# A change to a kernel

A Trainium2 kernel in raw Bass. Each change is traced through the code before it is run; then its result is given, and at the end why.

## The inputs

From the reference program:

~~~python
D_MODEL = 1024
BATCH = 1
SEQ = 1024
DEPTH = 1
DEC_BATCH = 8
DEC_SEQ = 8
PAST_LEN = 8192
PAGE_SIZE = 128
D_PLE = 256
A_HEADS = 8
A_HEAD_DIM = 64
A_WIDTH = A_HEADS * A_HEAD_DIM
DECAY_LORA = 64
AAA_LORA = 64
GATE_LORA = 128
GN_EPS_RWKV = 64e-5
B_HEADS = 4
B_QK_DIM = 64
B_V_DIM = 128
B_QK_WIDTH = B_HEADS * B_QK_DIM
B_WIDTH = B_HEADS * B_V_DIM
RET_CHUNK = 128
ROPE_BASE = 10000.0
GN_EPS = 1e-5
MIX_WIDTH = A_WIDTH + B_WIDTH
SHIFT_WIDTH = 3 * A_WIDTH + DECAY_LORA + AAA_LORA + GATE_LORA
IN_WIDTH = SHIFT_WIDTH + 2 * B_QK_WIDTH + 2 * B_WIDTH
N_GROUPS = 4
EXPERTS_PER_GROUP = 4
N_EXPERTS = N_GROUPS * EXPERTS_PER_GROUP
D_EXPERT = 256
TOP_K_INNER = 2
DEEPNORM_ALPHA = (2 * DEPTH) ** 0.25
DEEPNORM_BETA = (8 * DEPTH) ** -0.25
LN_EPS = 1e-5
kernel_name = "hybrid_rwkv7_retention_hmoe_step"
~~~

The reference program's inputs, by name, type and shape:

~~~text
x_prompt: float32 [1, 1024, 1024]
x_sample: float32 [8, 8, 1024]
p_prompt: float32 [1, 1, 1024, 256]
p_sample: float32 [1, 8, 8, 256]
state_wkv: float32 [1, 8, 8, 64, 64]
state_shift: float32 [1, 8, 1024]
state_ret: float32 [1, 8, 4, 64, 128]
w_in: float32 [1, 1024, 3328]
mu_shift: float32 [1, 1792]
w_decay_up: float32 [1, 64, 512]
decay_base: float32 [1, 512]
w_aaa_up: float32 [1, 64, 512]
aaa_base: float32 [1, 512]
w_gate_up: float32 [1, 128, 512]
k_k: float32 [1, 512]
k_a: float32 [1, 512]
r_k: float32 [1, 8, 64]
lnx_g: float32 [1, 8, 64]
lnx_b: float32 [1, 8, 64]
ret_gn_g: float32 [1, 4, 128]
ret_gn_b: float32 [1, 4, 128]
w_out: float32 [1, 1024, 1024]
ln1_g: float32 [1, 1024]
ln1_b: float32 [1, 1024]
router_coarse_w: float32 [1, 1024, 4]
router_coarse_b: float32 [1, 4]
router_fine_w: float32 [1, 1024, 16]
router_fine_b: float32 [1, 16]
expert_w1: float32 [1, 16, 1024, 256]
expert_w3: float32 [1, 16, 1024, 256]
expert_w2: float32 [1, 16, 256, 1024]
ln2_g: float32 [1, 1024]
ln2_b: float32 [1, 1024]
w_ple: float32 [1, 256, 1024]
w_ple_gate: float32 [1, 1024, 1024]
ple_norm_g: float32 [1, 1024]
~~~

## The kernel

This version passes the check below. Parts that the changes do not touch are left out, as marked.

~~~python
from contextlib import ExitStack
import numpy as np
import concourse.bass as bass
from concourse import mybir
F32 = mybir.dt.float32
F16 = mybir.dt.float16
U32 = mybir.dt.uint32
I32 = mybir.dt.int32
ALU = mybir.AluOpType
ACT = mybir.ActivationFunctionType
AX = mybir.AxisListType.X
P = 128
D = 1024
KD = D // P
SEQ = 1024
DB, DS = 8, 8
PAST = 8192
D_PLE = 256
HA, NA = 8, 64
WA = HA * NA
HB, NK, NV = 4, 64, 128
# ... lines 22 to 30 left out
NT = SEQ // P
TILES = NT + 1
TS = DB * DS
ROWS = TILES * P
SAMPLE0 = 1 + SEQ
LEVELS = 7
LEVELS_S = 3
MASKED = 5
# ... lines 39 to 44 left out
MC_GRAM, MC_D, MC_M0, MC_LVL, MC_CDEC, MC_BLK, MC_N = 0, 512, 1024, 1152, 1152 + 7 * 128, 1152 + 7 * 128 + 2, 1152 + 7 * 128 + 10
# ... lines 46 to 53 left out
def shape_constants():
# ... lines 55 to 80 left out
    mc = np.zeros((2, P, MC_N), np.float32)
# ... lines 82 to 113 left out
    def __init__(self, nc, ctx, name, per, by=1, primed=False):
        self.sem = ctx.enter_context(nc.semaphore(name)) if ctx is not None else nc.alloc_semaphore(name)
        self.per, self.by, self.primed = per, by, primed
# ... lines 117 to 119 left out
    def at(self, t, j=None):
        return (t * self.per + (self.per if j is None else j) + (1 if self.primed else 0)) * self.by
def split_hi(act, hi, x, scale):
    return act.activation(hi, x, ACT.Copy, scale=scale)
def split_lo(dve, lo, x, scale, hi):
    return dve.scalar_tensor_tensor(lo, x, scale, hi, ALU.mult, ALU.subtract)
def project(nc, soft, x_all, w_mixed, w_plain, mu, proj, sorted_h, load_next):
    nb = 6
    per = 2 * TILES
# ... lines 129 to 132 left out
    with ExitStack() as ctx:
        def sb(name, shape, dt=F32):
            return ctx.enter_context(nc.sbuf_tensor("pj_" + name, shape, dt))
        def sem(name):
            return ctx.enter_context(nc.semaphore("pj_" + name))
# ... lines 138 to 143 left out
        bank = [ctx.enter_context(nc.psum_tensor(f"pj_ps{b}", [P, 512], F32)) for b in range(nb)]
# ... lines 145 to 161 left out
        with nc.Block() as block:
            @block.sync
            def _(sp):
# ... lines 165 to 173 left out
                def store(i, q, mixed):
                    b = q % nb
                    rows = proj[P * (q % TILES):P * (q % TILES) + P]
# ... lines 177 to 199 left out
            def _(pe):
                def two_slices(i, mixed):
                    width, s0 = wide[mixed], 0 if mixed else MIXED
                    for q in range(per):
# ... lines 204 to 213 left out
                        for k in range(KD):
                            if m == 0 and k % kp == 0:
                                pe.wait_ge(w_lo, (s0 + 2 * i + u) * pieces + k // kp + 1)
                            for n, (x, y) in enumerate(((xh, wh_m), (xh, wl_m), (xl, wh_m))):
                                mm = nc.tensor.matmul(bank[b][:, 0:width], x[:, m, k], packed(y, u, mixed)[:, k], start=(k == 0 and n == 0), stop=(k == KD - 1 and n == 2))
# ... lines 219 to 296 left out
class MixerConstants:
    def __init__(self, nc, ctx):
        def sb(name, shape):
            return ctx.enter_context(nc.sbuf_tensor("mx_" + name, shape, F32))
# ... lines 301 to 303 left out
        self.mc, self.mcs = sb("mc", [P, MC_N]), sb("mcs", [P, MC_N])
        self.ident = sb("ident", [P, P])
# ... lines 306 to 312 left out
def mixer(nc, const, proj, fconst, s0T_d, r0_d, yT_d, wkv_p, ret_p, wkv_s, ret_s):
    signals = []
    with ExitStack() as ctx:
        def sb(name, shape):
            return ctx.enter_context(nc.sbuf_tensor("mx_" + name, shape, F32))
        def two(name, shape):
            return [sb(f"{name}{u}", shape) for u in range(2)]
        def sig(name, per, by=1, primed=False):
            signals.append(Signal(nc, None, "mx_" + name, per, by, primed))
            return signals[-1]
        vec, wlo, wga, mc, mcs, ident = const.vec, const.wlo, const.wga, const.mc, const.mcs, const.ident
        halves = sb("halves", [P, 8])
        one = sb("one", [P, 1])
# ... lines 326 to 342 left out
        em = two("em", [P, HA // 2, DB])
# ... lines 344 to 349 left out
        arT = sb("arT", [P, HA // 2, 2, P])
        bT = sb("bT", [P, HA // 2, P])
        kT = sb("kT", [P, HA // 2, P])
        qT = sb("qT", [P, 4, P])
        kTr = sb("kTr", [P, 2, P])
        G = sb("G", [P, HA, 4, P])
        scT = sb("scT", [P, HB, P])
        ET_all, M_all, MT_all, X_all = (sb(n, [P, HA, P]) for n in ("ET", "M", "MT", "X"))
        ET, M, MT, X = ([z[:, 4 * g:4 * g + 4] for g in range(2)] for z in (ET_all, M_all, MT_all, X_all))
        X6 = X[1].rearrange("p a (c d) -> p (a c) d", d=64)
        wsb = sb("wsb", [P, HA, NA])
        usb = sb("usb", [P, HA, NA])
        S = sb("S", [P, HA // 2, NA])
        S0 = sb("S0", [P, HA // 2, 2, NA])
# ... lines 364 to 375 left out
        r0 = sb("r0", [P, DB, 2, NV])
        wTs = sb("wTs", [64, 2, 4, 2, TS])
        oTs = sb("oTs", [P, 2, 2, TS])
        B = [ctx.enter_context(nc.psum_tensor(f"mx_ps{b}", [P, 512], F32)) for b in range(8)]
# ... lines 380 to 397 left out
        gram_d = sig("gram_d", HA)
        sc_d = sig("sc_d", 2)
        s0_d = sig("s0_d", 2)
        m0_d = sig("m0_d", 4)
        m_d = sig("m_d", 2 * MASKED)
        mt_d = sig("mt_d", 2 * MASKED + 1)
        state_d = sig("state_d", 7, primed=True)
        ya_d = sig("ya_d", 11, primed=True)
        yb_d = sig("yb_d", 9)
        lora_a = sig("lora_a", 2)
        loraT_a = sig("loraT_a", 1)
        tz_a = sig("tz_a", 2)
        gate_a = sig("gate_a", 1)
# ... lines 411 to 416 stand in the diff
        sil_a = sig("sil_a", 1)
        sq_a = sig("sq_a", 2)
        yT_a = sig("yT_a", 2, primed=True)
        rn_g = sig("rn_g", 1)
        mt0_g = sig("mt0_g", 4)
        et_g = sig("et_g", 2 * MASKED)
        rs_g = sig("rs_g", 2)
        sil1_g = sig("sil1_g", 1)
        sil_g = sig("sil_g", 1)
        loraT_p = sig("loraT_p", 1)
# ... lines 427 to 432 stand in the diff
        x_p = sig("x_p", 2 * MASKED + 1)
        m_p = sig("m_p", 2 * MASKED)
# ... lines 435 to 447 left out
        sw_p = sig("sw_p", 1)
        sw_a = sig("sw_a", 4)
# ... lines 450 to 460 left out
        def later(t, n):
            return not isinstance(t, int) or t >= n
        @block.sync
        def _(sp):
            def load(t, u, k, sample=False):
                if later(t, 2):
                    sp.wait_ge(ya_d.sem, ya_d.at(t - 2, 4))
                    sp.nop(nofuse=True)
                sp.wait_ge(mix_d.sem, mix_d.at(t, 0))
                if sample:
                    rows = proj[SAMPLE0:SAMPLE0 + DB * (DS + 1)].rearrange("(b t) c -> b t c", b=DB)
                    sp.dma_start(sh[u][0:TS, :], rows[:, 1:, 0:SHIFT_W]).then_inc(rwkv_in[u].sem, 16)
                    sp.dma_start(past[0:TS, :], rows[:, :DS, IN_W:]).then_inc(rwkv_in[u].sem, 16)
                    sp.dma_start(curB[u][0:TS, :], rows[:, 1:, SHIFT_W:IN_W]).then_inc(ret_in[u].sem, 16)
# ... lines 475 to 480 left out
            def store(t):
                sp.wait_ge(yT_a.sem, yT_a.at(t))
# ... lines 483 to 486 left out
            sp.dma_start(r0[:], r0_d).then_inc(s0T_in.sem, 16)
# ... lines 488 to 495 left out
            sp.wait_ge(state_d.sem, state_d.at(NT - 1))
            sp.dma_start(wkv_p, S[:]).then_inc(st_out.sem, 16)
# ... lines 498 to 501 left out
            sp.dma_start(ret_s, r0[:]).then_inc(st_out.sem, 16)
# ... lines 503 to 508 left out
        def _(pe):
            mm = nc.tensor.matmul
# ... lines 511 to 516 stand in the diff
                nc.tensor.transpose(B[0][:, P:2 * P], sh[u][:, 3 * WA + P:3 * WA + 2 * P], ident[:]).then_inc(loraT_p.sem, 1)
            def f_z(t, u):
                pe.wait_ge(loraT_a.sem, loraT_a.at(t))
                mm(B[1][:], loraT[0:64, 0:P], wlo[0:64, :], start=True, stop=True).then_inc(z_p.sem, 1)
                mm(B[0][:], loraT[64:128, 0:P], wlo[64:128, :], start=True, stop=True).then_inc(z_p.sem, 1)
                pe.wait_ge(z_d.sem, z_d.at(t, 1))
                mm(B[1][:], loraT[:, P:2 * P], wga[:], start=True, stop=True).then_inc(z_p.sem, 1)
            def f_cum(t, u):
                pe.wait_ge(lwa_d.sem, lwa_d.at(t, 1))
                mm(B[0][:], fc[u][:, FC_TI:FC_TI + P], lw[:], start=True, stop=True).then_inc(cum_p.sem, 1)
                pe.wait_ge(gate_a.sem, gate_a.at(t))
                mm(B[1][:], fc[u][:, FC_TE:FC_TE + P], lw[:], start=True, stop=True).then_inc(cum_p.sem, 1)
                pe.wait_ge(exp_a.sem, exp_a.at(t, 2))
                for q in range(HA // 2):
                    m = mm(B[0][:, q * DB:(q + 1) * DB], lw[:, q * P:(q + 1) * P], fc[u][:, FC_SEL:FC_SEL + DB], start=True, stop=True)
                m.then_inc(cum_p.sem, 1)
            def turn(t, u):
                srcs = [(e2, scaled_d, 4), (bt[u], scaled_d, 1), (e1, scaled_d, 3), (kt[u], scaled_d, 2)]
                for n, (src, s, j) in enumerate(srcs):
                    pe.wait_ge(s.sem, s.at(t, j))
                    if n >= 2:
                        pe.wait_ge(turn_a.sem, turn_a.at(t, n - 1))
# ... lines 539 to 544 stand in the diff
                    src = rot[:, q * P:(q + 1) * P] if q < 2 else qh[:, (q - 2) * P:(q - 1) * P]
                    m = nc.tensor.transpose(B[2][:, q * P:(q + 1) * P], src, ident[:])
                m.then_inc(turn_p.sem, 1)
                pe.wait_ge(turn_a.sem, turn_a.at(t, 4))
# ... lines 549 to 602 stand in the diff
                        for h in range(4):
                            m = mm(B[4 + g][:, h * P:(h + 1) * P], MT[g][:, h], X[g][:, h], start=True, stop=True)
                        m.then_inc(m_p.sem, 1)
# ... lines 606 to 618 stand in the diff
                nc.tensor.nop(nofuse=True)
                for h in range(HA):
                    m = mm(B[6][lo, 64 * h:64 * h + 64], X6[hi, h], MT_all[hi, h, hi], start=True, stop=True)
                m.then_inc(mt_p.sem, 1)
            def chunk(t, u, i, sample, last):
                n = TS if sample else P
                vA, vB = sh[u], curB[u]
                pe.wait_ge(mt_d.sem, mt_d.at(t, 2 * last if sample else None))
                if not sample:
                    pe.wait_ge(state_d.sem, state_d.at(t, 0))
# ... lines 629 to 637 left out
                if not sample:
# ... lines 639 to 642 left out
                    pe.wait_ge(s0_d.sem, s0_d.at(t))
                pe.wait_ge(x_a.sem, x_a.at(t, 2 * last if sample else None))
                for h in range(HA):
                    q, r = h // 2, slice(64 * (h % 2), 64 * (h % 2) + 64)
                    o = B[2][0:n, h * NA:(h + 1) * NA]
                    if sample:
                        mm(o, wTs[0:64, h % 2, q, 0], ident[0:64, 0:64], start=True, stop=False)
                    elif h % 2 == 0:
                        mm(B[2][:, h * NA:(h + 2) * NA], arT[:, q, 0], S0[:, q], start=True, stop=False)
                    m = mm(o, G[0:n, h, 2, 0:n], vA[0:n, 2 * WA + h * NA:2 * WA + (h + 1) * NA], start=False, stop=sample or h % 2 == 1)
                m.then_inc(w_p.sem, 1)
                if later(t, 1):
# ... lines 655 to 661 stand in the diff
                if sample:
                    token_sums(vblk_d, vnew_p, kt[u], rv_spread, (0, 1))
                pe.wait_ge(u_a.sem, u_a.at(t))
                pe.wait_ge(m_d.sem, m_d.at(t, 2 * last - 2 if sample else None))
                if not sample:
                    for q in range(HA // 2):
                        cols, val = slice(q * P, (q + 1) * P), slice(2 * WA + q * P, 2 * WA + (q + 1) * P)
                        mm(B[5][:, cols], bt[u][:, cols], usb[:, 2 * q:2 * q + 2], start=True, stop=False)
                        m = mm(B[5][:, cols], kt[u][:, cols], vA[:, val], start=False, stop=True)
                    m.then_inc(ds_p.sem, 1)
                for h in range(HA):
                    q, r = h // 2, slice(64 * (h % 2), 64 * (h % 2) + 64)
                    o = B[4][0:n, h * NA:(h + 1) * NA]
                    if sample:
                        mm(o, wTs[0:64, h % 2, q, 1], ident[0:64, 0:64], start=True, stop=False)
                    elif h % 2 == 0:
                        mm(B[4][:, h * NA:(h + 2) * NA], arT[:, q, 1], S0[:, q], start=True, stop=False)
                    mm(o, G[0:n, h, 1, 0:n], usb[0:n, h], start=False, stop=False)
                    m = mm(o, G[0:n, h, 3, 0:n], vA[0:n, 2 * WA + h * NA:2 * WA + (h + 1) * NA], start=False, stop=sample or h % 2 == 1)
# ... lines 681 to 707 stand in the diff
                        pe.wait_ge(rnew_d.sem, 2 * n + q - 1)
                    for o in range(2):
                        h = 2 * q + o
                        m = mm(B[q][64 * o:64 * o + 64, :], kh[0][0:TS, h * NK:(h + 1) * NK], rv_spread[4 * n + h], start=True, stop=True)
# ... lines 712 to 721 left out
            def turn_y(t, n):
                s, b = ((yb_d, 1), (ya_d, 0))[n]
                if n == 0:
                    pe.wait_ge(exp_a.sem, exp_a.at(NT if later(t, NT - 1) and isinstance(t, int) else t + 2))
                pe.wait_ge(s.sem, s.at(t))
                pe.wait_ge(yT_a.sem, yT_a.at(t, 0))
                for q in range(4):
                    src = y[:, 8 * b + 2 * q:8 * b + 2 * q + 2].rearrange("p h d -> p (h d)")
                    m = nc.tensor.transpose(B[b][:, q * P:(q + 1) * P], src, ident[:])
                m.then_inc(yT_p.sem, 1)
            def start():
                const.wait(pe)
                pe.wait_ge(ret_in[0].sem, 32)
                f_loraT(0, 0)
                f_z(0, 0)
# ... lines 737 to 743 stand in the diff
                f_loraT(t + 1, 1 - u)
                level(t, 4)
                f_z(t + 1, 1 - u)
                level(t, 5)
                level6(t)
                pe.wait_ge(ret_in[1 - u].sem, (i + 1 + u) * 32)
                f_cum(t + 1, 1 - u)
# ... lines 751 to 760 stand in the diff
                token_sums(vblk_d, vnew_p, kt[0], rv_spread, (2, 3))
                token_sums(ublk_d, unew_p, bt[0], u_spread, range(4), vsum_d)
# ... lines 763 to 766 left out
        def _(act):
            fn = nc.scalar.activation
            cp = nc.scalar.copy
# ... lines 770 to 777 left out
            def f_loraT(t):
                act.wait_ge(loraT_p.sem, loraT_p.at(t))
                cp(loraT[:], B[0][:, 0:2 * P]).then_inc(loraT_a.sem, 1)
# ... lines 781 to 785 left out
            def f_gate(t, u):
                act.wait_ge(z_p.sem, z_p.at(t, 3))
                if later(t, 2):
                    act.wait_ge(ya_d.sem, ya_d.at(t - 2))
                cp(gate[u][:], B[1][:]).then_inc(gate_a.sem, 1)
            def f_exp(t, u):
                act.wait_ge(cum_p.sem, cum_p.at(t, 1))
                fn(e1[:], B[0][:], ACT.Exp).then_inc(exp_a.sem, 1)
                act.wait_ge(kk_d.sem, kk_d.at(t, 2))
                fn(e3[:], B[0][:], ACT.Exp, scale=-1.0).then_inc(exp_a.sem, 1)
                act.wait_ge(cum_p.sem, cum_p.at(t, 2))
                fn(e2[:], B[1][:], ACT.Exp).then_inc(exp_a.sem, 1)
                act.wait_ge(cum_p.sem, cum_p.at(t, 3))
                fn(em[u][:], B[0][:, 0:HA // 2 * DB].rearrange("p (q b) -> p q b", b=DB), ACT.Exp).then_inc(exp_a.sem, 1)
            def turn(t):
                outs = [(arT[:, :, 0], 2, 512), (bT[:], 3, 512), (arT[:, :, 1], 2, 512), (kT[:], 3, 512), (qT[:], 2, 512), (kTr[:], 3, 256)]
# ... lines 802 to 807 stand in the diff
                    act.wait_ge(x_p.sem, x_p.at(t, n))
                    if j > 1:
                        act.wait_ge(mt_p.sem, mt_p.at(t, n - 2))
                    cp(X[g][:], B[2 + g][:].rearrange("p (h t) -> p h t", t=P)).then_inc(x_a.sem, 1)
            def level6(t):
# ... lines 813 to 826 stand in the diff
                fn(sg[:], curB[u][:, 1024:1536], ACT.Tanh, scale=0.5).then_inc(sil_a.sem, 1)
            def tail(t, u, n, sample):
                if not sample:
                    silu_in(t, u)
                act.wait_ge(w_p.sem, w_p.at(t))
                cp(wsb[0:n], B[2][0:n].rearrange("p (h d) -> p h d", h=HA)).then_inc(w_a.sem, 1)
                if sample:
# ... lines 834 to 837 left out
                cp(usb[0:n], B[3][0:n].rearrange("p (h d) -> p h d", h=HA)).then_inc(u_a.sem, 1)
                if later(t, 1):
                    turn_y(t - 1, 1)
                act.wait_ge(yb_d.sem, yb_d.at(t, 3))
                fn(sq[:], y[:, 8:16].rearrange("p h d -> p (h d)"), ACT.Square).then_inc(sq_a.sem, 1)
            def square_a(t):
                act.wait_ge(ya_d.sem, ya_d.at(t, 3))
                fn(t2[:], y[:, 0:8].rearrange("p h d -> p (h d)"), ACT.Square).then_inc(sq_a.sem, 1)
            def turn_y(t, n):
# ... lines 847 to 849 left out
                cp(yT[:, 4 - 4 * n:8 - 4 * n], B[1 - n][:].rearrange("p (k t) -> p k t", t=P)).then_inc(yT_a.sem, 1)
# ... lines 851 to 858 left out
            def body(t, u, i):
# ... lines 860 to 868 left out
                level(t, 4)
                f_z(t + 1, 1 - u)
                level(t, 5)
                f_gate(t + 1, 1 - u)
                level6(t)
                f_exp(t + 1, 1 - u)
# ... lines 875 to 883 stand in the diff
                square_a(NT)
                turn_y(NT, 0)
# ... lines 886 to 888 left out
        def _(dve):
# ... lines 890 to 916 left out
            def f_kk2(t, u):
                dve.wait_ge(rn_g.sem, rn_g.at(t))
                tt(heads(kk[:], HA), heads(kk[:], HA), over(rn[:], NA), ALU.mult).then_inc(kk_d.sem, 1)
# ... lines 920 to 922 left out
                if later(t, 2):
                    dve.wait_ge(ya_d.sem, ya_d.at(t - 2))
# ... lines 925 to 927 left out
            def f_scale(t, u):
                dve.wait_ge(exp_a.sem, exp_a.at(t, 2))
# ... lines 930 to 933 left out
                dve.wait_ge(exp_a.sem, exp_a.at(t, 3))
# ... lines 935 to 941 left out
            def f_rot(t, u, k):
# ... lines 943 to 946 left out
                sin = fc[u][:, FC_SIN:FC_SIN + 32].unsqueeze(1).broadcast_to([P, 16, 32])
# ... lines 948 to 952 left out
                tt(r4[:, :, 0], a4[:, :, 0], b4[:, :, 1], ALU.subtract).then_inc(rot_d.sem, 1)
                tt(r4[:, :, 1], b4[:, :, 0], a4[:, :, 1], ALU.add).then_inc(rot_d.sem, 1)
# ... lines 955 to 989 stand in the diff
                        tt(x, half(B[4 + g][:], 0), x, ALU.add).then_inc(m_d.sem, 1)
                    dve.wait_ge(mt_p.sem, mt_p.at(t, n))
                    x = half(MT[g].rearrange("p h t -> p (h t)"), 1)
                    tt(x, half(B[6 + g][:], 1), x, ALU.add).then_inc(mt_d.sem, 1)
            def level6(t):
                lo, hi = slice(0, 64), slice(64, P)
                dve.wait_ge(mt_p.sem, mt_p.at(t, 2 * MASKED + 1))
                nc.vector.tensor_copy(MT_all[lo, :, hi], B[6][lo].rearrange("p (h d) -> p h d", d=64)).then_inc(mt_d.sem, 1)
# ... lines 998 to 1016 left out
            def moments_a(t, u, sample):
                moments(ya_d, t, 0, HA, NA, (y_p, B[4]), yA)
                dve.wait_ge(sil_g.sem, sil_g.at(t))
                dve.wait_ge(bonus_d.sem, bonus_d.at(t if sample else t + 1))
                tt(heads(t1[:], HA), heads(sh[u][:, 2 * WA:3 * WA], HA), over(bonus[u][:], NA), ALU.mult).then_inc(ya_d.sem, 1)
            def tail(t, u, c):
                moments_b(t)
                dve.wait_ge(dr_p.sem, dr_p.at(t))
                for h in range(HB):
                    q, r = h // 2, slice(64 * (h % 2), 64 * (h % 2) + 64)
                    stt(R[r, q, h % 2], R[r, q, h % 2], c[r, MC_CDEC + q:MC_CDEC + q + 1], B[7][r, q * NV:(q + 1) * NV], ALU.mult, ALU.add).then_inc(state_d.sem, 1)
# ... lines 1028 to 1086 left out
            def v_sum(pairs):
                for j in pairs:
                    dve.wait_ge(vnew_p.sem, j + 1)
                    tt(s0T[:, :, j], B[(5, 7, 2, 3)[j]][:].rearrange("p (b d) -> p b d", b=DB), s0T[:, :, j], ALU.add).then_inc(vsum_d.sem, 1)
            def u_spreads():
                dve.wait_ge(u_a.sem, u_a.at(NT))
                dve.wait_ge(x_p.sem, x_p.at(NT, 2 * (LEVELS_S - 1)))
                dve.wait_ge(mt_p.sem, mt_p.at(NT, 2 * (LEVELS_S - 1)))
                head_spread(u_spread, lambda h: usb[0:TS, h], ublk_d)
            def u_sum(pairs):
                for j in pairs:
                    dve.wait_ge(unew_p.sem, j + 1)
                    st = s0T[:, :, j]
                    tt(st, B[(5, 7, 2, 3)[j]][:].rearrange("p (b d) -> p b d", b=DB), st, ALU.add).then_inc(usum_d.sem, 1)
                    dve.wait_ge(usum_d.sem, j + 1)
                    tt(st, st, over(em[0][:, j], NA), ALU.mult).then_inc(unew_d.sem, 1)
            def start():
                nc.vector.memset(S[:], 0.0).then_inc(s_zero.sem, 1)
                nc.vector.memset(R[:], 0.0).then_inc(s_zero.sem, 1)
                nc.vector.memset(S0[:], 0.0).then_inc(s_zero.sem, 1)
                dve.wait_ge(s_zero.sem, 3)
                state_d.prime(dve)
                ya_d.prime(dve)
# ... lines 1110 to 1114 left out
                f_lwa(0)
                f_kk2(0, 0)
# ... lines 1117 to 1138 stand in the diff
                f_rot(t + 1, 1 - u, i + u)
                f_scale(t + 1, 1 - u)
# ... lines 1141 to 1153 stand in the diff
                v_sum((0, 1))
                norms1b(NT)
# ... lines 1156 to 1165 left out
        def _(pool):
            tt = nc.gpsimd.tensor_tensor
            def f_rn(t):
                pool.wait_ge(kk_d.sem, kk_d.at(t, 3))
# ... lines 1170 to 1182 stand in the diff
                for g in range(2):
                    pool.wait_ge(x_p.sem, x_p.at(t, 2 * (j - 2) + g + 1))
                    mask_e(t, g, j, c)
            def tail(t, u):
                pool.wait_ge(sil_a.sem, sil_a.at(t))
                tt(sg[:], sg[:], one[:].broadcast_to([P, WA]), ALU.add).then_inc(sil1_g.sem, 1)
                pool.wait_ge(sil1_g.sem, sil1_g.at(t))
                tt(sg[:], sg[:], curB[u][:, 1024:1536], ALU.mult).then_inc(sil_g.sem, 1)
            def norms(t):
                pool.wait_ge(yb_d.sem, yb_d.at(t, 5))
                tt(rs[:, HA:], var[:, HA:], halves[:, 0:HB], ALU.pow).then_inc(rs_g.sem, 1)
                pool.wait_ge(ya_d.sem, ya_d.at(t, 6))
# ... lines 1195 to 1233 left out
def merge(nc, soft, x_rows, shift_p, shift_s, yT_d, w_out, w_router, vec2, ident_d, ident, halves, h_rows, h_dram, logits):
    pieces = 4
    kp = KD // pieces
    with ExitStack() as ctx:
        def sb(name, shape):
            return ctx.enter_context(nc.sbuf_tensor("mg_" + name, shape, F32))
        def half_precision(name, shape):
            return ctx.enter_context(nc.sbuf_tensor("mg_" + name, shape, F16))
        def two(name, shape):
            return [sb(f"{name}{u}", shape) for u in range(2)]
        def sig(name, per, by=1, primed=False):
            return Signal(nc, ctx, "mg_" + name, per, by, primed)
# ... lines 1246 to 1252 left out
        B = [ctx.enter_context(nc.psum_tensor(f"mg_ps{b}", [P, 512], F32)) for b in range(8)]
# ... lines 1254 to 1266 left out
        turn_a = sig("turn_a", 2, primed=True)
        router_p = sig("router_p", 1, primed=True)
        logit_d = sig("logit_d", 1, primed=True)
        with nc.Block() as block:
# ... lines 1271 to 1282 left out
            def _(sp):
# ... lines 1284 to 1290 left out
                last = x_rows[SAMPLE0:SAMPLE0 + DB * (DS + 1)].rearrange("(b t) c -> b t c", b=DB)[:, DS]
# ... lines 1292 to 1410 left out
def route(nc, soft, weights, logits, h_rows, rconst, slot_u, weight, tile_expert, sorted_h):
    n = TILES
    with ExitStack() as ctx:
        def sb(name, shape, dt=F32):
            return ctx.enter_context(nc.sbuf_tensor("rt_" + name, shape, dt))
# ... lines 1416 to 1421 left out
        O = sb("O", [P, n, NE])
# ... lines 1423 to 1434 left out
        exp_a = Signal(nc, ctx, "rt_exp_a", 1)
# ... lines 1436 to 1441 left out
        with nc.Block() as block:
# ... lines 1443 to 1454 left out
            def _(pe):
                pe.wait_ge(step.sem, O_READY)
                rows = O[:].rearrange("p n e -> p (n e)")
# ... lines 1458 to 1460 left out
            def _(pool):
                pool.wait_ge(slots_d.sem, 1)
                for t in range(n):
                    rows = P if t < NT else TS
# ... lines 1465 to 1540 left out
class ExpertWeights:
    ahead = 4
    early = 2
    def __init__(self, nc, ctx, w13_d, w2_d):
        def ring(name, shape):
            return [ctx.enter_context(nc.sbuf_tensor(f"ex_{name}{u}", shape, F32)) for u in range(self.ahead)]
# ... lines 1547 to 1557 left out
def experts(nc, weights, ident, tile_expert, sorted_h, sorted_y, const, w_ple, w_pgate, vec3):
# ... lines 1559 to 1563 left out
    with ExitStack() as ctx:
        def ring(n, name, shape):
            return [ctx.enter_context(nc.sbuf_tensor(f"ex_{name}{u}", shape, F32)) for u in range(n)]
        def sig(name, per, by=1, primed=False):
            return Signal(nc, ctx, "ex_" + name, per, by, primed)
# ... lines 1569 to 1571 left out
        B = [ctx.enter_context(nc.psum_tensor(f"ex_ps{b}", [P, 512], F32)) for b in range(7)]
# ... lines 1573 to 1575 left out
        turn_a = sig("turn_a", 2)
# ... lines 1577 to 1584 left out
        with nc.Block() as block:
# ... lines 1586 to 1629 left out
            def _(pe):
                mm = nc.tensor.matmul
# ... lines 1632 to 1735 left out
        self.hi = Signal(nc, ctx, "fi_w_hi", 1)
        self.lo = Signal(nc, ctx, "fi_w_lo", 1, primed=True)
# ... lines 1738 to 1763 left out
def finish(nc, soft, const, ident, halves, h_dram, slot_u, weight, sorted_y, pT_d, out_d):
    with ExitStack() as ctx:
        def sb(name, shape, dt=F32):
            return ctx.enter_context(nc.sbuf_tensor("fi_" + name, shape, dt))
        def two(name, shape, dt=F32):
            return [sb(f"{name}{u}", shape, dt) for u in range(2)]
        def sig(name, per, by=1, primed=False):
            return Signal(nc, ctx, "fi_" + name, per, by, primed)
# ... lines 1772 to 1791 left out
        turn_a, turn_d = sig("turn_a", 2), sig("turn_d", 2)
# ... lines 1793 to 1799 left out
        with nc.Block() as block:
# ... lines 1801 to 1807 left out
            def first(t):
                return isinstance(t, int) and t == 0
# ... lines 1810 to 1840 left out
            def _(pool):
                def gather(t, u):
                    rows = TS if t == NT else P
# ... lines 1844 to 1971 left out
def program(nc, a, o):
    proj = nc.dram_tensor("proj", (ROWS, PROJ_W), F32, kind="Internal").ap()
# ... lines 1974 to 1976 left out
    with ExitStack() as soft:
# ... lines 1978 to 1983 left out
        with ExitStack() as ctx:
# ... lines 1985 to 1987 left out
            ident = ctx.enter_context(nc.sbuf_tensor("ident", [P, P], F32))
# ... lines 1989 to 1998 left out
def layout(inputs):
    z = {n: np.asarray(a) for n, a in inputs.items()}
    out = {}
    rows = np.zeros((ROWS, D), np.float32)
# ... lines 2003 to 2052 left out
~~~

## The check

Each version is built for the chip and then run in the instruction-level simulator with its race detector on. The run must end, and the outputs must be finite and agree with the reference within bounds. A version can fail by a data race, a semaphore race, a deadlock, NaN or inf, wrong values, a read of memory that it has not written, or a refusal by the build. The simulator fills memory that was never written with NaN and refuses most reads of bytes that still belong to an earlier tile.

## Change 1, to the kernel above

~~~diff
--- before.py
+++ after.py
@@ -411,6 +411,7 @@
         kksq_a = sig("kksq_a", 1)
         exp_a = sig("exp_a", 4)
         turn_a = sig("turn_a", 6)
+        l_a = sig("l_a", 2)
         x_a = sig("x_a", 2 * MASKED + 1)
         w_a = sig("w_a", 1)
         u_a = sig("u_a", 1)
@@ -427,6 +428,7 @@
         z_p = sig("z_p", 3)
         cum_p = sig("cum_p", 3)
         turn_p = sig("turn_p", 6)
+        l_p = sig("l_p", 1)
         gram_p = sig("gram_p", HA)
         sc_p = sig("sc_p", 1)
         l0_p = sig("l0_p", 2)
@@ -511,6 +513,8 @@
             def f_loraT(t, u):
                 pe.wait_ge(lora_d.sem, lora_d.at(t))
                 pe.wait_ge(exp_a.sem, exp_a.at(t, 0))
+                if later(t, 1):
+                    pe.wait_ge(sc_d.sem, sc_d.at(t - 1))
                 if later(t, 2):
                     pe.wait_ge(yT_a.sem, yT_a.at(t - 3))
                 nc.tensor.transpose(B[0][:, 0:P], sh[u][:, 3 * WA:3 * WA + P], ident[:])
@@ -539,6 +543,16 @@
                     for q in range(4):
                         m = nc.tensor.transpose(B[2 + n % 2][:, q * P:(q + 1) * P], src[:, q * P:(q + 1) * P], ident[:])
                     m.then_inc(turn_p.sem, 1)
+                    if n == 1:
+                        lower(t)
+                if later(t, 1):
+                    pe.wait_ge(yb_d.sem, yb_d.at(t - 1, 3))
+                    pe.wait_ge(state_d.sem, state_d.at(t - 1, 4))
+                for g in range(2):
+                    pe.wait_ge(l_a.sem, l_a.at(t, g + 1))
+                    for h in range(4):
+                        m = nc.tensor.transpose(B[6 + g][:, h * P:(h + 1) * P], G[:, 2 * h + g, 0], ident[:])
+                    m.then_inc(l0_p.sem, 1)
                 pe.wait_ge(rot_d.sem, rot_d.at(t))
                 pe.wait_ge(turn_a.sem, turn_a.at(t, 3))
                 for q in range(4):
@@ -549,54 +563,54 @@
                 for q in range(2):
                     m = nc.tensor.transpose(B[3][:, q * P:(q + 1) * P], rot[:, (q + 2) * P:(q + 3) * P], ident[:])
                 m.then_inc(turn_p.sem, 1)
-            def grams(t):
-                pe.wait_ge(turn_a.sem, turn_a.at(t, 4))
-                pe.wait_ge(state_d.sem, state_d.at(t, 0))
-                if later(t, 1):
-                    pe.wait_ge(yb_d.sem, yb_d.at(t - 1, 3))
-                    pe.wait_ge(ya_d.sem, ya_d.at(t - 1, 3))
-                def turn_l(g):
-                    pe.wait_ge(gram_d.sem, gram_d.at(t, 4 * g + 4))
-                    if g == 0:
-                        pe.wait_ge(turn_a.sem, turn_a.at(t, 5))
-                    else:
-                        pe.wait_ge(turn_a.sem, turn_a.at(t, 6))
-                    for h in range(4):
-                        m = nc.tensor.transpose(B[2 + g][:, h * P:(h + 1) * P], G[:, 4 * g + h, 0], ident[:])
-                    m.then_inc(l0_p.sem, 1)
+            def lower(t):
+                pe.wait_ge(turn_a.sem, turn_a.at(t, 2))
+                pe.wait_ge(exp_a.sem, exp_a.at(t))
+                if later(t, 2):
+                    pe.wait_ge(yT_a.sem, yT_a.at(t - 2))
                 for h in range(HA):
                     q, r = h // 2, slice(64 * (h % 2), 64 * (h % 2) + 64)
-                    if h >= 2:
-                        pe.wait_ge(gram_d.sem, gram_d.at(t, h - 1))
-                    mm(B[4 + h % 2][:, 0:2 * P], bT[r, q], arT[r, q], start=True, stop=True)
-                    mm(B[4 + h % 2][:, 2 * P:], kT[r, q], arT[r, q], start=True, stop=True).then_inc(gram_p.sem, 1)
-                    if h == 5:
-                        turn_l(0)
+                    m = mm(B[h % 2][:, q * P:(q + 1) * P], bT[r, q], arT[r, q, 0], start=True, stop=True)
+                m.then_inc(l_p.sem, 1)
+            def grams(t, q):
+                if q == 0:
+                    pe.wait_ge(turn_a.sem, turn_a.at(t, 4))
+                    pe.wait_ge(l_a.sem, l_a.at(t))
+                else:
+                    pe.wait_ge(gram_d.sem, gram_d.at(t, 2 * q))
+                rows = (slice(0, 64), slice(64, P))
+                for o, r in enumerate(rows):
+                    mm(B[o][:, 0:P], bT[r, q], arT[r, q, 1], start=True, stop=True)
+                for o, r in enumerate(rows):
+                    mm(B[o][:, P:3 * P], kT[r, q], arT[r, q], start=True, stop=True).then_inc(gram_p.sem, 1)
+            def scores(t):
                 pe.wait_ge(turn_a.sem, turn_a.at(t, 6))
-                if isinstance(t, int) and t == NT:
-                    pe.wait_ge(sw_a.sem, 4)
-                for h in (0, 2, 1, 3):
+                pe.wait_ge(gram_d.sem, gram_d.at(t))
+                for h in range(HB):
                     q, r = h // 2, slice(64 * (h % 2), 64 * (h % 2) + 64)
-                    m = mm(B[6 + h % 2][:, q * P:(q + 1) * P], kTr[r, q], qT[r, q], start=True, stop=True)
+                    m = mm(B[h % 2][:, q * P:(q + 1) * P], kTr[r, q], qT[r, q], start=True, stop=True)
                 m.then_inc(sc_p.sem, 1)
-                turn_l(1)
             def level(t, j, last=LEVELS - 1):
                 n = 2 * (j - 1)
                 for g in range(2):
                     pe.wait_ge(et_g.sem, et_g.at(t, n + g + 1))
                     if j == 1:
                         pe.wait_ge(m0_d.sem, m0_d.at(t, 2 * g + 2))
+                        pe.wait_ge(turn_a.sem, turn_a.at(t, 6))
                     else:
                         pe.wait_ge(m_d.sem, m_d.at(t, n - 2 + g + 1))
                     for h in range(4):
                         m = mm(B[2 + g][:, h * P:(h + 1) * P], ET[g][:, h], M[g][:, h], start=True, stop=True)
                     m.then_inc(x_p.sem, 1)
+                if j == 1:
+                    grams(t, 2)
+                    pe.wait_ge(state_d.sem, state_d.at(t, 0))
+                    if later(t, 1):
+                        pe.wait_ge(ya_d.sem, ya_d.at(t - 1, 3))
                 for g in range(2):
                     pe.wait_ge(x_a.sem, x_a.at(t, n + g + 1))
                     if j == 1:
                         pe.wait_ge(mt0_g.sem, mt0_g.at(t, 2 * g + 2))
-                        pe.wait_ge(gram_d.sem, gram_d.at(t))
-                        pe.wait_ge(sc_d.sem, sc_d.at(t))
                     else:
                         pe.wait_ge(mt_d.sem, mt_d.at(t, n - 2 + g + 1))
                     if j < last:
@@ -606,13 +620,17 @@
                     for h in range(4):
                         m = mm(B[6 + g][:, h * P:(h + 1) * P], X[g][:, h], MT[g][:, h], start=True, stop=True)
                     m.then_inc(mt_p.sem, 1)
+                    if j == 1 and g == 0:
+                        grams(t, 3)
+                if j == 1:
+                    scores(t)
             def level6(t):
                 n = 2 * MASKED
                 lo, hi = slice(0, 64), slice(64, P)
                 pe.wait_ge(m_d.sem, m_d.at(t, n))
                 nc.tensor.nop(nofuse=True)
                 for h in range(HA):
-                    m = mm(B[2][hi, 64 * h:64 * h + 64], G[lo, h, 0, hi], M_all[lo, h, lo], start=True, stop=True)
+                    m = mm(B[2][hi, 64 * h:64 * h + 64], G[lo, 2 * (h % 4) + h // 4, 0, hi], M_all[lo, h, lo], start=True, stop=True)
                 m.then_inc(x_p.sem, 1)
                 pe.wait_ge(mt_d.sem, mt_d.at(t, n))
                 pe.wait_ge(x_a.sem, x_a.at(t, n + 1))
@@ -655,7 +673,7 @@
                     turn_y(t - 1, 0)
                 pe.wait_ge(w_a.sem, w_a.at(t))
                 for h in range(HA):
-                    m = mm(B[3][0:n, h * NA:(h + 1) * NA], MT[h // 4][0:n, h % 4, 0:n], wsb[0:n, h], start=True, stop=True)
+                    m = mm(B[3][0:n, h * NA:(h + 1) * NA], MT[h % 2][0:n, h // 2, 0:n], wsb[0:n, h], start=True, stop=True)
                 m.then_inc(u_p.sem, 1)
                 if later(t, 1):
                     turn_y(t - 1, 1)
@@ -681,27 +699,25 @@
                 m.then_inc(y_p.sem, 1)
             def sample_in():
                 pe.wait_ge(s0T_in.sem, 32)
-                pe.wait_ge(turn_a.sem, turn_a.at(NT, 3))
-                pe.wait_ge(exp_a.sem, exp_a.at(NT))
-                pe.wait_ge(yT_a.sem, yT_a.at(NT - 2))
+                pe.wait_ge(turn_a.sem, turn_a.at(NT, 6))
+                for q in range(2):
+                    for b in range(DB):
+                        for par in range(2):
+                            r = slice(64 * par, 64 * par + 64)
+                            m = mm(B[2 + par][:, q * TS + b * DS:q * TS + (b + 1) * DS], r0[r, b, q], qT[r, 2 + q, b * DS:(b + 1) * DS], start=True, stop=True)
+                m.then_inc(sw_p.sem, 1)
+                pe.wait_ge(state_d.sem, state_d.at(NT, 0))
+                pe.wait_ge(ya_d.sem, ya_d.at(NT - 1, 3))
                 for q in range(4):
                     for b in range(DB):
                         for par in range(2):
                             r = slice(64 * par, 64 * par + 64)
-                            out = B[par][0:64, q * P:(q + 1) * P].rearrange("p (w t) -> p w t", w=2)[:, :, b * DS:(b + 1) * DS]
+                            out = B[4 + par][0:64, q * P:(q + 1) * P].rearrange("p (w t) -> p w t", w=2)[:, :, b * DS:(b + 1) * DS]
                             m = mm(out, s0T[r, b, q], arT[r, q, :, b * DS:(b + 1) * DS], start=True, stop=True)
                 m.then_inc(sw_p.sem, 1)
-                pe.wait_ge(turn_a.sem, turn_a.at(NT, 5))
-                pe.wait_ge(yb_d.sem, yb_d.at(NT - 1, 3))
-                pe.wait_ge(state_d.sem, state_d.at(NT, 0))
-                for q in range(2):
-                    for b in range(DB):
-                        for par in range(2):
-                            r = slice(64 * par, 64 * par + 64)
-                            m = mm(B[6 + par][:, q * TS + b * DS:q * TS + (b + 1) * DS], r0[r, b, q], qT[r, 2 + q, b * DS:(b + 1) * DS], start=True, stop=True)
-                m.then_inc(sw_p.sem, 1)
+                pe.wait_ge(sw_a.sem, 4)
             def ret_sums(n):
-                pe.wait_ge(sw_a.sem, 2)
+                pe.wait_ge(sc_d.sem, sc_d.at(NT))
                 for q in range(2):
                     pe.wait_ge(rblk_d.sem, 2 * n + q + 1)
                     if n > 0:
@@ -737,7 +753,8 @@
                 f_cum(0, 0)
             def body(t, u, i):
                 turn(t, u)
-                grams(t)
+                grams(t, 0)
+                grams(t, 1)
                 level(t, 1)
                 level(t, 2)
                 level(t, 3)
@@ -751,10 +768,11 @@
                 chunk(t, u, i, False, LEVELS - 1)
             def end():
                 turn(NT, 0)
+                grams(NT, 0)
+                grams(NT, 1)
                 sample_in()
-                grams(NT)
+                level(NT, 1, LEVELS_S - 1)
                 ret_sums(0)
-                level(NT, 1, LEVELS_S - 1)
                 ret_sums(1)
                 level(NT, 2, LEVELS_S - 1)
                 chunk(NT, 0, NT // 2, True, LEVELS_S - 1)
@@ -802,6 +820,10 @@
                 for n, (out, b, w) in enumerate(outs):
                     act.wait_ge(turn_p.sem, turn_p.at(t, n + 1))
                     cp(out, B[b][:, 0:w].rearrange("p (q t) -> p q t", t=P)).then_inc(turn_a.sem, 1)
+                    if n == 1:
+                        act.wait_ge(l_p.sem, l_p.at(t))
+                        for g in range(2):
+                            cp(G[:, g::2, 0], B[g][:].rearrange("p (h t) -> p h t", t=P)).then_inc(l_a.sem, 1)
             def level(t, j):
                 for g in range(2):
                     n = 2 * (j - 1) + g + 1
@@ -813,14 +835,14 @@
                 act.wait_ge(x_p.sem, x_p.at(t, 2 * MASKED + 1))
                 act.wait_ge(mt_p.sem, mt_p.at(t, 2 * MASKED))
                 cp(X6[64:P], B[2][64:P].rearrange("p (h d) -> p h d", d=64)).then_inc(x_a.sem, 1)
-            def sample_w():
+            def sample_o():
                 act.wait_ge(sw_p.sem, 1)
                 for par in range(2):
-                    cp(wTs[:, par], B[par][0:64, :].rearrange("p (q w t) -> p q w t", q=4, w=2)).then_inc(sw_a.sem, 1)
-            def sample_o():
+                    cp(oTs[:, par], B[2 + par][:, 0:2 * TS].rearrange("p (q t) -> p q t", q=2)).then_inc(sw_a.sem, 1)
+            def sample_w():
                 act.wait_ge(sw_p.sem, 2)
                 for par in range(2):
-                    cp(oTs[:, par], B[6 + par][:, 0:2 * TS].rearrange("p (q t) -> p q t", q=2)).then_inc(sw_a.sem, 1)
+                    cp(wTs[:, par], B[4 + par][0:64, :].rearrange("p (q w t) -> p q w t", q=4, w=2)).then_inc(sw_a.sem, 1)
             def silu_in(t, u):
                 if later(t, 1):
                     act.wait_ge(yb_d.sem, yb_d.at(t - 1))
@@ -875,9 +897,9 @@
                 tail(t, u, P, False)
             def end():
                 turn(NT)
+                sample_o()
+                square_a(NT - 1)
                 sample_w()
-                square_a(NT - 1)
-                sample_o()
                 level(NT, 1)
                 level(NT, 2)
                 tail(NT, 0, TS, True)
@@ -955,35 +977,36 @@
                 dve.wait_ge(rot_d.sem, rot_d.at(t, 4))
                 for out, c0, col in ((qh, 0, FC_CROSS), (kh[u], 256, FC_KDEC)):
                     tt(heads(out[:], HB), heads(rot[:, c0:c0 + 256], HB), over(fc[u][:, col:col + HB], NK), ALU.mult).then_inc(rot_d.sem, 1)
-            def grams(t, u, c, sample):
-                def first(g):
+            def lowers(t, c):
+                m0 = c[:, MC_M0:MC_M0 + P].unsqueeze(1).broadcast_to([P, 4, P])
+                for g in range(2):
                     dve.wait_ge(l0_p.sem, l0_p.at(t, g + 1))
-                    m0 = c[:, MC_M0:MC_M0 + P].unsqueeze(1).broadcast_to([P, 4, P])
-                    tt(M[g][:], B[2 + g][:].rearrange("p (h t) -> p h t", t=P), m0, ALU.mult).then_inc(m0_d.sem, 1)
+                    tt(M[g][:], B[6 + g][:].rearrange("p (h t) -> p h t", t=P), m0, ALU.mult).then_inc(m0_d.sem, 1)
                     dve.wait_ge(m0_d.sem, m0_d.at(t, 2 * g + 1))
                     tt(M[g][:], M[g][:], ident[:].unsqueeze(1).broadcast_to([P, 4, P]), ALU.add).then_inc(m0_d.sem, 1)
-                for h in range(HA):
+            def grams(t, q, c):
+                for h in (2 * q, 2 * q + 1):
                     dve.wait_ge(gram_p.sem, gram_p.at(t, h + 1))
-                    tt(G[:, h].rearrange("p a b -> p (a b)"), B[4 + h % 2][:], c[:, MC_GRAM:MC_GRAM + 512], ALU.mult).then_inc(gram_d.sem, 1)
-                    if h == 6:
-                        first(0)
+                    tt(G[:, h, 1:4].rearrange("p a b -> p (a b)"), B[h % 2][:, 0:3 * P], c[:, MC_GRAM + P:MC_GRAM + 4 * P], ALU.mult).then_inc(gram_d.sem, 1)
+            def scores(t, c):
                 dve.wait_ge(sc_p.sem, sc_p.at(t))
                 for o in range(2):
                     dmask = c[:, MC_D + 256 * o:MC_D + 256 * o + 256].rearrange("p (h t) -> p h t", h=2)
-                    tt(scT[:, o::2], B[6 + o][:, 0:256].rearrange("p (h t) -> p h t", h=2), dmask, ALU.mult).then_inc(sc_d.sem, 1)
-                first(1)
-                if not sample:
-                    dve.wait_ge(exp_a.sem, exp_a.at(t))
-                    dve.wait_ge(state_d.sem, state_d.at(t, 0))
-                    for o in range(2):
-                        r = slice(64 * o, 64 * o + 64)
-                        decay = em[u][r, :, 0].unsqueeze(2).broadcast_to([64, 4, NA])
-                        tt(S0[r, :, o], S[r], decay, ALU.mult).then_inc(s0_d.sem, 1)
-            def level(t, j, last=LEVELS - 1):
+                    tt(scT[:, o::2], B[o][:, 0:256].rearrange("p (h t) -> p h t", h=2), dmask, ALU.mult).then_inc(sc_d.sem, 1)
+            def decayed_state(t, u):
+                dve.wait_ge(exp_a.sem, exp_a.at(t))
+                dve.wait_ge(state_d.sem, state_d.at(t, 0))
+                for o in range(2):
+                    r = slice(64 * o, 64 * o + 64)
+                    decay = em[u][r, :, 0].unsqueeze(2).broadcast_to([64, 4, NA])
+                    tt(S0[r, :, o], S[r], decay, ALU.mult).then_inc(s0_d.sem, 1)
+            def level(t, j, c, last=LEVELS - 1):
                 def half(x, side):
                     return x.rearrange("p (n two b) -> p n two b", two=2, b=1 << j)[:, :, side]
                 for g in range(2):
                     n = 2 * (j - 1) + g + 1
+                    if j == 1:
+                        grams(t, 2 + g, c)
                     if j < last:
                         dve.wait_ge(m_p.sem, m_p.at(t, n))
                         x = half(M[g].rearrange("p h t -> p (h t)"), 0)
@@ -1117,22 +1140,26 @@
                 f_rot(0, 0, 0)
                 f_scale(0, 0)
             def body(t, u, i):
-                grams(t, u, mc, False)
+                lowers(t, mc)
+                grams(t, 0, mc)
+                grams(t, 1, mc)
+                level(t, 1, mc)
+                scores(t, mc)
+                decayed_state(t, u)
                 if later(t, 1):
                     norms1(t - 1)
-                level(t, 1)
-                level(t, 2)
+                level(t, 2, mc)
                 f_mix(t + 1, 1 - u, i + u)
-                level(t, 3)
+                level(t, 3, mc)
                 f_lora(t + 1, 1 - u)
                 f_kk1(t + 1, 1 - u)
                 if later(t, 1):
                     norms2(t - 1)
-                level(t, 4)
+                level(t, 4, mc)
                 f_z(t + 1)
                 if later(t, 1):
                     norms3(t - 1, 1 - u)
-                level(t, 5)
+                level(t, 5, mc)
                 f_lwa(t + 1)
                 f_kk2(t + 1, 1 - u)
                 level6(t)
@@ -1141,13 +1168,16 @@
                 tail(t, u, mc)
             def end():
                 ret_spread()
-                grams(NT, 0, mcs, True)
+                lowers(NT, mcs)
+                grams(NT, 0, mcs)
+                grams(NT, 1, mcs)
+                level(NT, 1, mcs, LEVELS_S - 1)
+                scores(NT, mcs)
                 ret_new(0)
                 norms1(NT - 1)
-                level(NT, 1, LEVELS_S - 1)
                 ret_new(1)
                 norms2(NT - 1)
-                level(NT, 2, LEVELS_S - 1)
+                level(NT, 2, mcs, LEVELS_S - 1)
                 norms3(NT - 1, 1)
                 v_spread()
                 moments_b(NT)
@@ -1170,13 +1200,13 @@
                 tt(rn[:], ss[:], halves[:, 0:HA], ALU.pow).then_inc(rn_g.sem, 1)
             def mask_e(t, g, j, c):
                 m = c[:, MC_LVL + j * P:MC_LVL + (j + 1) * P].unsqueeze(1).broadcast_to([P, 4, P])
-                tt(ET[g][:], G[:, 4 * g:4 * g + 4, 0], m, ALU.mult).then_inc(et_g.sem, 1)
+                tt(ET[g][:], G[:, g::2, 0], m, ALU.mult).then_inc(et_g.sem, 1)
             def first(t, c):
                 m0 = c[:, MC_LVL:MC_LVL + P].unsqueeze(1).broadcast_to([P, 4, P])
                 for g in range(2):
-                    pool.wait_ge(gram_d.sem, gram_d.at(t, 4 * g + 4))
+                    pool.wait_ge(l_a.sem, l_a.at(t, g + 1))
                     mask_e(t, g, 1, c)
-                    tt(MT[g][:], G[:, 4 * g:4 * g + 4, 0], m0, ALU.mult).then_inc(mt0_g.sem, 1)
+                    tt(MT[g][:], G[:, g::2, 0], m0, ALU.mult).then_inc(mt0_g.sem, 1)
                     pool.wait_ge(mt0_g.sem, mt0_g.at(t, 2 * g + 1))
                     tt(MT[g][:], MT[g][:], ident[:].unsqueeze(1).broadcast_to([P, 4, P]), ALU.add).then_inc(mt0_g.sem, 1)
             def level(t, j, c):
~~~

### Trace

1. Hunks in order.
- New signals `l_a` (per 2) and `l_p` (per 1).
- PE `f_loraT`: adds a wait on `sc_d.at(t - 1)` before writing B[0].
- PE `turn`: calls `lower(t)` after n == 1; transposes `G[:, 2h+g, 0]` into B[6+g], signalling `l0_p`.
- PE `lower` writes B[0], B[1]; `grams(t, q)` and `scores` move to B[0], B[1].
- PE `level`: at j == 1 adds waits and calls `grams(t, 2)`, `grams(t, 3)`, `scores`.
- `level6` and `chunk`: head index remapped.
- `sample_in`: o part into B[2+par], w part into B[4+par]; `ret_sums` waits on `sc_d.at(NT)`.
- ACT: copies B[g] to `G[:, g::2, 0]`; `sample_o` and `sample_w` swap order and change banks.
- DVE: `lowers`, `grams`, `scores`, `decayed_state`. Pool waits on `l_a`.

2. Does the head mapping agree? `lower` puts head h in B[h%2] at column q·128. ACT copies block k of B[g] to head 2k+g, so `G[:, h, 0]` is head h. Group g, slot k holds head 2k+g. In `chunk`, `MT[h % 2][.., h // 2]` matches. In `level6`, index h of `M_all` is group h//4, slot h%4, head 2(h%4)+h//4, as written (h=5 gives head 3). The G blocks were [b·a, b·r, k·a, k·r]. New `grams` writes b·r at 0:128 and k·(a,r) at 128:384, and DVE stores blocks 1:4 with mask columns P:4P. This is consistent.

3. Block 0 is no longer multiplied by `MC_GRAM[0:P]`. Its readers all mask it: `m0`, `MC_LVL` levels, or the `[lo, hi]` block in `level6`. The mask contents are left out (lines 55 to 113), so whether the level masks lie inside the dropped mask cannot be read.

4. Are row-tile writes kept apart? The Trainium skill's "PSUM — Partial Sum Buffer" states that different PE row tiles may not hit one bank at once. In `lower`, `grams`, `scores` and `sample_in`, rows 0:64 go to the even bank and rows 64:128 to the odd bank. Every group is start=True, stop=True on its own columns, so no open accumulation is cleared.

5. Is B[0]/B[1] free when `lower(t)` writes? ACT `f_exp(t)` reads are covered by `exp_a.at(t)`. ACT `turn_y(t-2)` reads are covered by `yT_a.at(t-2)`, which for t=2 is 0·2+2+1 = 3: the prime plus both copies of tile 0. If t is a loop register, `later` is true at t=0 and the value is -1; the existing `yT_a.at(t - 3)` has the same form, and its lowering is left out. DVE `scores(t-1)` is covered through `f_loraT(t)`, which waits `sc_d.at(t-1)` earlier on PE. The chain after that is `lower` → `l_p` → ACT copy → `l_a` → `grams(t,0)`. `grams(t,q)` waits `gram_d.at(t,2q)`, meaning both heads of q-1 are evacuated. `scores` waits `gram_d.at(t)` = 8t+8. `f_loraT(t+1)` waits `sc_d.at(t)`. The chain has no gap.

6. ACT overwriting `G[:, g::2, 0]`: the earlier readers are PE (`level6`, transposes of t-1) and Pool `mask_e(t-1, ·, 5)`. ACT waits `l_p.at(t)`, which is attached to a matmul that follows those PE reads and PE's wait on `et_g.at(t-1, 10)`. The same skill page says matmuls complete in program order. DVE's write of `G[:, h, 1:4]` follows `gram_p` of tile t, after `chunk(t-1)` on PE. Both are ordered.

7. New transposes into B[6], B[7] in `turn(t)`: `yb_d.at(t-1, 3)` was the old guard for B[6]. For B[7], `state_d` is primed with per 7, so `at(t-1, 4)` = 7(t-1)+5, the prime plus the four `stt` reads of B[7] in `tail(t-1)`. DVE `level6(t-1)` reading B[6] is covered by the `mt_d` wait in `chunk`. DVE `lowers` reads B[6+g], and PE overwrites it in level 1 only after `m0_d.at(t, 2g+2)`. M is rewritten after `l0_p`, which follows PE's last reads of M.

8. B[4], B[5] in level 1: the old `state_d.at(t, 0)` and `ya_d.at(t-1, 3)` waits now stand before the second loop. B[2], B[3] in level 1: `turn_a.at(t, 6)` covers the qT and kTr copies. The dropped `gram_d` and `sc_d` waits guarded banks that `grams` and `scores` no longer use.

9. Does Pool's earlier start race on MT or ET? `first(t)` now waits only `l_a.at(t, g+1)`. That follows `l_p(t)`, after the `chunk(t-1)` matmul reading MT and after DVE's last MT write, through `mt_d`. ET's last readers are the level-5 matmuls of t-1. This holds through the PE chain.

10. Deadlock in a body trip? PE `turn(t)` waits on DVE `tail(t-1)`, whose part waited for here (`yb_d` 3, `state_d` 4) needs only `chunk(t-1)`. ACT at n=1 waits `l_p`; PE `lower` needs `turn_a` 2, already given, and `exp_a.at(t)` from the previous ACT body. It also needs `yT_a.at(t-2)` from ACT `tail(t-1)`, whose `turn_y(t-2, ·)` needs `chunk(t-1)`. In level 1, PE runs x, grams2, m0, mt0, grams3, m1, mt1, scores. DVE runs grams2, m0, mt0, grams3, m1, mt1, scores. `grams(t,3)` needs `gram_d` 6, given at DVE grams2. `state_d.at(t,0)` and `ya_d.at(t-1,3)` come from DVE `tail(t-1)`, as they did for the old `grams`. No cycle forms.

11. `decayed_state` keeps its waits and its `s0_d` count of 2, and sits after `scores`, as before. PE reads S0 behind `s0_d.at(t)`. `chunk` reads scT and G; its `mt_d` wait covers later DVE work than `scores` and `grams`. The simulator's treatment of that as ordering rests on DVE's in-order queue; in the old code the waits were explicit, through `sc_d` in level 1. They are still explicit: `f_loraT(t+1)` waits `sc_d.at(t)` and `scores` waits `gram_d.at(t)`, both before `chunk(t)`. For NT, `ret_sums` supplies the `sc_d` wait.

12. End phase. `sample_in` waits `turn_a.at(NT,6)` before writing B[2], B[3], then `state_d.at(NT,0)` and `ya_d.at(NT-1,3)` before B[4], B[5]. The order of `sw_p` (o first, w second) matches ACT's `sample_o` then `sample_w`. `sw_a` ≥ 4 precedes level 1's writes to B[2..5]. Between them ACT `square_a(NT-1)` needs `ya_d.at(NT-1,3)`, from DVE work before `end`. `ret_sums(0)` writes B[q] after `sc_d.at(NT)`, then waits `rblk_d`; DVE `ret_spread` is first in `end`. DVE `ret_new(0)` now follows `level(NT,1)` and `scores`, matching PE. `ret_sums(1)` waits `rnew_d` from `ret_new(0)`. The bodies of `ret_spread` and `ret_new` are left out. `turn_y(NT-1)` in `chunk` writes B[0], B[1] after `mt_d` of level 2, which follows `ret_new(1)` on DVE as before.

13. Operands: ACT reads PSUM and writes a strided fp32 SBUF view; `G[:, h, 1:4]` is contiguous; DVE has one PSUM input; Pool touches SBUF only. Two semaphores are added to roughly 70 in `mixer`; the full total cannot be formed.

14. No fault was found in the printed lines. The riskiest new access is PE writing B[0]/B[1] in `lower`, closed by `exp_a.at(t)`, `yT_a.at(t - 2)` and `sc_d.at(t - 1)`. Residual risk lies in the unseen masks (wrong values) and the unseen end-phase DVE code (race). The version is expected to pass.

Verdict before the run: it passes the check (chance of passing: 77 in 100).

### Result

The version passed the check. It also gave the right result on a Trainium2 chip.

## Why change 1 passed

A near version failed with a data race:

~~~text
PsumBankConflict: PSUM bank conflict (core 0): PE WRITE(mx_ps1) and the earlier PE WRITE(mx_ps1) both use PSUM bank 1, partitions 0-31, and nothing orders them: the earlier instruction is PE instruction #1751 and engine PE is only synchronized with PE instructions through #1747. PSUM collision: two Tensor Engine matmuls from different row tiles (stationary operands at SBUF partitions 64 and 0, tiling mode 64x128) write the same PSUM bank quadrant (partitions 0-127 and 0-127) without ordering. The PE array runs different row tiles of one tiling mode concurrently; on trn2 this is NRT error 1004 (PSUM_COLLISION) at 4 or more fp32 columns per matmul and silently wrong sums at 1-2 columns.
[cut]
~~~

From that version to this one (the hunks that bear on the fault; 5 others are left out):

~~~diff
--- before.py
+++ after.py
@@ -569,7 +569,7 @@
                 if later(t, 2):
                     pe.wait_ge(yT_a.sem, yT_a.at(t - 2))
-                for h in (0, 5, 2, 7, 4, 1, 6, 3):
+                for h in range(HA):
                     q, r = h // 2, slice(64 * (h % 2), 64 * (h % 2) + 64)
-                    m = mm(B[h // 4][:, h % 4 * P:(h % 4 + 1) * P], bT[r, q], arT[r, q, 0], start=True, stop=True)
+                    m = mm(B[h % 2][:, q * P:(q + 1) * P], bT[r, q], arT[r, q, 0], start=True, stop=True)
                 m.then_inc(l_p.sem, 1)
             def grams(t, q):
@@ -824,5 +824,5 @@
                         act.wait_ge(l_p.sem, l_p.at(t))
                         for g in range(2):
-                            cp(G[:, 4 * g:4 * g + 4, 0], B[g][:].rearrange("p (h t) -> p h t", t=P)).then_inc(l_a.sem, 1)
+                            cp(G[:, g::2, 0], B[g][:].rearrange("p (h t) -> p h t", t=P)).then_inc(l_a.sem, 1)
             def level(t, j):
                 for g in range(2):
~~~

The easiest place to break was the new `lower(t)`: eight matmuls with no wait between them, whose stationary operand `bT[r, q]` starts at SBUF partition 0 for even h and 64 for odd h. These are different PE row tiles. The rule stands in the Trainium skill's "PSUM — Partial Sum Buffer" and in the message: different row tiles of one tiling mode run concurrently and must not write one bank quadrant unordered.

The line that keeps it is `mm(B[h % 2][:, q * P:(q + 1) * P], bT[r, q], arT[r, q, 0], ...)`. The bank and the slice `r` both follow `h % 2`, so B[0] receives partition 0 writes and B[1] partition 64 writes.

The near version wrote `B[h // 4]` in the order `(0, 5, 2, 7, 4, 1, 6, 3)`, giving banks 0, 1, 0, 1, 1, 0, 1, 0. Head 7 (partition 64) and head 4 (partition 0) write B[1] back to back. This fits the message's pair: bank 1, partitions 64 and 0, and the earlier instruction #1751 is the fourth after #1747, as head 7 is the fourth in that order. Disjoint columns do not help; the skill page reports error 1004 on trn2 from 4 fp32 columns, and these write 128. A chip run of that version: not run.

Bank g now holds heads 2k+g, so `G[:, g::2, 0]` puts head h at index h.

The trace in hindsight. Step 4 decided it: row tile and bank share the parity of h, the very rule the near version broke. Step 2 confirmed the head remap. One clause of step 12 has the order wrong: `ret_sums(0)` waits on `rblk_d` before each write to B[q], not after it.

Steps 3, 5, 12 and 13 rested on left-out lines or an estimate: the mask contents, `yT_a.at(t - 2)` when t is a register, `ret_spread` and `ret_new`, and the semaphore total. Step 7 took `yb_d.at(t - 1, 3)` as the B[6] guard without the reading lines. Step 10 said that the part of DVE `tail(t-1)` waited for there needs only `chunk(t-1)`, though `moments_b` and the rest of `tail` are left out. The pass and the correct chip result settle the mask doubt and the semaphore count; the race detector found nothing in the end phase. Step 14 named the cross-engine waits on `lower` as the riskiest point, not its bank choice.

To carry over. When a change adds back-to-back matmuls of one tiling mode whose stationary operands start at SBUF partitions 0 and 64, list bank and start partition for each trip, and check that no bank quadrant receives both without a wait for the earlier one or an explicit drain between. After regrouping heads by bank, check the head index at every writer and reader.
